# A change to a kernel

A Trainium2 kernel in raw Bass. Each change is traced through the code before it is run; then its result is given, and at the end why.

## The inputs

From the reference program:

~~~python
D_MODEL = 1024
BATCH = 1
SEQ = 512
DEPTH = 1
GRID_W = 64
CTX_LEN = 256
RET_HEADS = 4
RET_QK_DIM = 128
RET_V_DIM = 256
RET_CHUNK = 128
ROPE_THETA = 10000.0
RET_QK_W = RET_HEADS * RET_QK_DIM
RET_V_W = RET_HEADS * RET_V_DIM
SGU_GROUPS = 4
SGU_CHUNK = 128
SGU_WIDTH = 1024
N_EXPERTS = 16
EC_CAPACITY_FACTOR = 2
D_EXPERT = 1024
LN_EPS = 1e-6
DEEPNORM_ALPHA = (2.0 * DEPTH) ** 0.25
DEEPNORM_BETA = (8.0 * DEPTH) ** -0.25
IN_WIDTHS = (RET_QK_W, RET_QK_W, RET_V_W, RET_V_W, SGU_WIDTH, SGU_WIDTH, D_MODEL, D_MODEL)
IN_OFFSETS = tuple(sum(IN_WIDTHS[:i + 1]) for i in range(len(IN_WIDTHS) - 1))
D_IN = sum(IN_WIDTHS)
kernel_name = "hybrid_retention_sgu_ecmoe_dit"
~~~

The reference program's inputs, by name, type and shape:

~~~text
x: float32 [1, 512, 1024]
c: float32 [1, 1024]
ctx: float32 [1, 256, 1024]
c_ctx: float32 [1024]
w_ada: float32 [1, 1024, 6144]
b_ada: float32 [1, 6144]
w_in: float32 [1, 1024, 7168]
b_in: float32 [1, 7168]
ret_decay_f: float32 [1, 4]
ret_decay_b: float32 [1, 4]
ret_gn_w: float32 [1, 1024]
ret_gn_b: float32 [1, 1024]
sgu_ln_w: float32 [1, 1024]
sgu_ln_b: float32 [1, 1024]
sgu_w: float32 [1, 4, 128, 128]
sgu_b: float32 [1, 4, 128]
w_pa: float32 [1, 1024, 1024]
w_pb: float32 [1, 1024, 1024]
w_o: float32 [1, 1024, 1024]
b_o: float32 [1, 1024]
ln1_w: float32 [1, 1024]
ln1_b: float32 [1, 1024]
w_router: float32 [1, 1024, 16]
b_router: float32 [1, 16]
w_gate: float32 [1, 16, 1024, 1024]
w_up: float32 [1, 16, 1024, 1024]
w_down: float32 [1, 16, 1024, 1024]
ln2_w: float32 [1, 1024]
ln2_b: float32 [1, 1024]
~~~

## The kernel

This version passes the check below. Parts that the changes do not touch are left out, as marked.

~~~python
from contextlib import ExitStack
import numpy as np
import concourse.bass as bass
from concourse import mybir
F32 = mybir.dt.float32
F32R = mybir.dt.float32r
ALU = mybir.AluOpType
ACT = mybir.ActivationFunctionType
AX_X = mybir.AxisListType.X
P = 128
BANKS = 8
BANK = 512
# ... lines 13 to 15 left out
DEPTH = 1
ALPHA = (2.0 * DEPTH) ** 0.25
# ... lines 18 to 24 left out
        self.number, self.bank, self.drainer = {}, {}, {}
        self.names, self.turn = [], 0
    def add(self, name, drainer, bank=None, banks=BANKS):
        if bank is None:
            bank = self.turn % banks
            self.turn = bank + 1
        self.number[name] = len(self.names) + 1
        self.bank[name], self.drainer[name] = bank, drainer
        self.names.append(name)
# ... lines 34 to 40 left out
def shape_constants(seq, heads_dim):
# ... lines 42 to 55 left out
    scale = np.float32(heads_dim ** -0.5)
    rope = np.stack([both, turn, both * scale, turn * scale], 1).astype(np.float32)
    return table, np.ascontiguousarray(rope.reshape(seq // P, P, 4, heads_dim))
def mixer_and_experts(nc, t):
    x_d, ctx_d, out_d = t["x"], t["ctx"], t["out"]
    _, SEQ, D = x_d.shape
    CTX = ctx_d.shape[1]
    HEADS = t["ret_decay_f"].shape[1]
    D_IN = t["w_in"].shape[2]
    NE = t["w_gate"].shape[1]
# ... lines 66 to 70 left out
    T, C, K = SEQ // P, CTX // P, D // P
    CAP = CAPACITY_FACTOR * SEQ // NE
    PAIRS = NE // 2
# ... lines 74 to 91 left out
    J = Jobs()
    J.add("cols", "act", banks=7)
    for i in range(T + C):
        for h in range(2):
            J.add(("xT", i, h), "act", banks=7)
    J.add("modrow", "act", bank=7)
    J.add("mod", "dve", bank=6)
    J.turn = 0
    def group_jobs(g):
        who = "act" if g.rstrip("01") in ("g", "pa", "ga", "pb", "gb", "u") else "dve"
        for j in range(4):
            J.add((g, j), who)
        if g in WITH_CTX:
            for j in range(C):
                J.add((g, T + j), who)
    def state_jobs(h):
        J.add(("kv0", h), "act")
        for j in range(T - 1):
            J.add(("kv", h, j), "dve")
        J.add(("sc", h), "dve")
    for g in ("k", "q", "v0", "v1"):
        group_jobs(g)
    J.add(("qT", 0), "act")
    J.add(("kT", 0), "act")
    state_jobs(0)
    for h in range(HEADS):
        if h + 1 < HEADS:
            J.add(("qT", h + 1), "act")
            J.add(("kT", h + 1), "act")
        J.add(("o", h, 0), "act")
        J.add(("o", h, 1), "act")
        if h + 1 < HEADS:
            state_jobs(h + 1)
    for half in range(2):
        group_jobs(f"g{half}")
        for c in range(4 * half, 4 * half + 4):
            J.add(("oT", c), "dve")
    for g in ("pa0", "ga0", "pa1", "ga1"):
        group_jobs(g)
    J.add("swT", "act")
    group_jobs("vs0")
    group_jobs("vs1")
    for half in range(2):
        group_jobs(f"u{half}")
        for c in range(4 * half, 4 * half + 4):
            J.add(("sp", c), "dve")
    for i in range(8):
        J.add(("row", i), "act")
    for g in ("pb0", "gb0", "pb1", "gb1", "wo0", "wo1"):
        group_jobs(g)
# ... lines 142 to 148 stand in the diff
    raw_uses = [("ada", k) for k in range(K)]
    rows_left = [("row", n) for n in range(2 * K)]
    raw_uses += [(ORDER[0], 0), (ORDER[0], 1)]
    for gi, g in enumerate(ORDER):
        if gi + 1 < len(ORDER):
            raw_uses += [(ORDER[gi + 1], 0), (ORDER[gi + 1], 1)]
        for _ in range(ROW_CHUNKS_AFTER.get(g, 0)):
            raw_uses.append(rows_left.pop(0))
    assert not rows_left
    raw_at = {u: n for n, u in enumerate(raw_uses)}
    with ExitStack() as ctx:
        small_at = [SBUF_START]
        def small(name, shape, dt=F32):
            n = int(np.prod(shape[1:])) * 4
            a = nc.alloc_sbuf_tensor_at(name, list(shape), dt, offset=small_at[0])
            small_at[0] += (n + 31) // 32 * 32
            assert small_at[0] <= SBUF_START + AREA
            return a
        def at(kib, name, shape, dt=F32):
            return nc.alloc_sbuf_tensor_at(name, list(shape), dt, offset=place(kib))
# ... lines 169 to 171 left out
        ident_slots = small("ident_slots", [P, P + 64 + 4])
        ident = ident_slots[:, 0:P]
        slot_ramp = ident_slots[:, P:P + 64]
        ramps = ident_slots[:, P + 64:P + 68]
        ones = small("ones", [P, P])
        vec_rows = small("vec_rows", [80, P])
        cols = small("cols", [P, 80])
        c_wide = small("c_wide", [P, K, 32])
        mod = small("mod", [P, 16, 2])
        stats = small("stats", [P, 6, 2, 6])
        moments = small("moments", [P, 6, 2])
        rstd = small("rstd", [P, 6])
        o_stats = small("o_stats", [P, T * HEADS, 6])
        o_moments = small("o_moments", [P, T * HEADS, 2])
        o_rstd = small("o_rstd", [P, T * HEADS])
        v_stats = small("v_stats", [P, T, 2, 6])
        v_moments = small("v_moments", [P, T, 2])
        v_rstd = small("v_rstd", [P, T])
        l_stats = small("l_stats", [P, 3 * T, 2, 6])
        l_moments = small("l_moments", [P, 3 * T, 2])
        l_rstd = small("l_rstd", [P, 3 * T])
        l_nmr = small("l_nmr", [P, 3 * T])
        powers = small("powers", [P, 16])
        decay = small("decay", [P, 2 * HEADS])
        decay_w = small("decay_w", [P, 4, 2 * HEADS])
        log_gamma = small("log_gamma", [P, 2 * HEADS])
        zeta_arg = small("zeta_arg", [P, 6, HEADS])
# ... lines 199 to 205 stand in the diff
        pos_t = small("pos_t", [P, T, NE])
        top8 = small("top8", [NE, 2, 8])
        gate_col = small("gate_col", [P, 1])
        raw = at(8, "raw", [P, RAW, 2048])
        w_hi = at(32, "w_hi", [P, 2, 2048], F32R)
        w_lo = at(48, "w_lo", [P, 2, 2048], F32R)
        h_hi = at(64, "h_hi", [P, K, SEQ], F32R)
        h_lo = at(80, "h_lo", [P, K, SEQ], F32R)
        x_in = at(96, "x_in", [P, T + C, D])
        xn_t = at(120, "xn_t", [P, K, SEQ + CTX])
# ... lines 216 to 218 left out
        h_tmp = at(182, "h_tmp", [P, 2, SEQ + CTX])
# ... lines 220 to 229 left out
        q_t = at(152, "q_t", [P, 2, SEQ])
        k_t = at(156, "k_t", [P, 2, SEQ])
        q_f = at(160, "q_f", [P, 2, SEQ])
        q_b = at(164, "q_b", [P, 2, SEQ])
        kz = at(168, "kz", [P, 2, 2, T - 1, DK])
        kcz = at(140, "kcz", [P, 2, 2, C, DK])
        sm = at(176, "sm", [P, 2, SEQ])
# ... lines 237 to 239 left out
        g_t = at(96, "g_t", [P, K, SEQ])
        r_hi = at(112, "r_hi", [P, K, SEQ], F32R)
        r_lo = at(128, "r_lo", [P, K, SEQ], F32R)
        prod = at(144, "prod", [P, 2, SEQ])
        ya = at(96, "ya", [P, K, SEQ])
        gate_s = at(148, "gate_s", [P, 2, SEQ])
# ... lines 246 to 248 left out
        u_t = at(196, "u_t", [P, 4, SEQ])
# ... lines 250 to 252 left out
        s_hi = at(112, "s_hi", [P, K, SEQ], F32R)
        s_lo = at(128, "s_lo", [P, K, SEQ], F32R)
        pb_s = at(200, "pb_s", [P, 4, SEQ])
        y_hi = at(168, "y_hi", [P, K, SEQ], F32R)
        y_lo = at(184, "y_lo", [P, K, SEQ], F32R)
        xa = at(96, "xa", [P, T, D])
        b_o = at(112, "b_o_s", [P, D])
        ln_rows = at(200, "ln_rows", [P, 2, D])
        ln_tmp = at(144, "ln_tmp", [P, 2, D])
        h2 = at(112, "h2", [P, T, D])
# ... lines 263 to 268 stand in the diff
        rank = at(30, "rank", [NE, SEQ])
        RING = 8
        ring_at = (64, 80, 128, 48, 168, 184, 144, 112)
        ring = [at(kib, f"ring{n}", [P, 2, 2, FE]) for n, kib in enumerate(ring_at)]
        sel = at(24, "sel", [P, T, P], F32R)
        sel_t = at(26, "sel_t", [P, SEQ], F32R)
        silu_s = at(28, "silu_s", [P, FE])
        ye = at(28, "ye", [P, D])
        x_rows = at(160, "x_rows", [P, D])
# ... lines 278 to 292 left out
        router_landed = sem("router_landed")
# ... lines 294 to 300 left out
        ln1_landed = sem("ln1_landed")
        ln2_landed = sem("ln2_landed")
        stored = sem("stored")
        bank_full = sem("bank_full")
        act_drained = sem("act_drained")
        dve_drained = sem("dve_drained")
# ... lines 307 to 319 left out
        exp_in = sem("exp_in")
# ... lines 321 to 334 left out
        w_applied = sem("w_applied")
        b_applied = sem("b_applied")
# ... lines 337 to 340 left out
        h2_copied = sem("h2_copied")
        acc_scaled = sem("acc_scaled")
# ... lines 343 to 353 left out
        drained_by = {"act": act_drained, "dve": dve_drained}
        def wait_full(eng, job):
            eng.wait_ge(bank_full, J.full(job))
        def wait_drained(eng, job):
            eng.wait_ge(drained_by[J.drainer[job]], J.drained(job))
        def bank(job):
            return ps[:, J.bank[job], :]
# ... lines 361 to 374 left out
        vec = nc.vector
        act_e = nc.scalar
# ... lines 377 to 380 left out
        def _(sp):
            w_ada = t["w_ada"][0]
            for n, use in enumerate(raw_uses):
                kind, part = use
                if n >= RAW:
                    was, was_part = raw_uses[n - RAW]
                    if was == "ada":
                        sp.wait_ge(ada_used, was_part + 1)
                    elif was == "row":
                        sp.wait_ge(rows_summed, was_part + 1)
                    else:
                        sp.wait_ge(lo_made, 2 * number_of[was] + was_part + 1)
                slot = raw_slot(use)
                if kind == "ada":
                    sp.dma_start(slot, w_ada[part * P:(part + 1) * P, 0:2 * D]).then_inc(raw_landed[n % RAW], 16)
                elif kind == "row":
                    k, side = part % K, part // K
                    sp.dma_start(slot, w_ada[k * P:(k + 1) * P, 2 * D * (1 + side):2 * D * (2 + side)])\
                        .then_inc(raw_landed[n % RAW], 16)
                else:
                    _, w, first = GROUP_LIST[number_of[kind]]
                    rows = w[part * 4 * P:(part + 1) * 4 * P, first:first + 512].rearrange("(k p) n -> p k n", p=P)
                    sp.dma_start(slot.rearrange("p (k n) -> p k n", k=4), rows).then_inc(raw_landed[n % RAW], 16)
            def load_chunk(i, c):
                pair, m = c // CHUNKS, c % CHUNKS
                for e in range(2):
                    sp.dma_start(ring[c % RING][:, e, :, :], expert_w[m // 4][4 * i + (2 * pair + e), m % 4])\
                        .then_inc(ring_landed[c % RING], 16)
# ... lines 409 to 414 stand in the diff
                    sp.wait_ge(h2_made, T)
                if c == 7:
                    sp.wait_ge(h2_split, T)
                    wait_full(sp, ("h2T", T - 1, 1))
                if c >= RING:
                    sp.wait_ge(chunk_used, c - RING + 1)
                load_chunk(0, c)
            with sp.Fori(1, PAIRS // 2) as i:
                for c in range(2 * CHUNKS):
                    sp.wait_ge(chunk_used, 2 * CHUNKS * i + (c - RING + 1))
                    load_chunk(i, c)
            out_v = out_d.rearrange("b (t p) d -> (b t) p d", p=P)
            for i in range(T):
                if i < T - 1:
                    sp.wait_ge(out_ready, i + 1)
                else:
                    sp.wait_ge(last_ready, 1)
                sp.dma_start(out_v[i], xa[:, i, :]).then_inc(stored, 16)
            sp.wait_ge(stored, 16 * T)
        @block.gpsimd
        def _(pool):
# ... lines 436 to 453 left out
            for j, row in enumerate((t["b_in"][0, OFF_VS:OFF_VS + D], t["sgu_ln_w"][0], t["sgu_ln_b"][0])):
                pool.dma_start(vs_rows[:, j, :], row.partition_broadcast(P)).then_inc(vs_rows_landed, 16)
# ... lines 456 to 465 left out
            pool.dma_start(sgu_b[:, :, :].rearrange("p g q -> p (g q)"),
                           t["sgu_b"][0].rearrange("g q -> (g q)").partition_broadcast(P)).then_inc(sgu_b_landed, 16)
            pool.wait_ge(y_made, K)
            pool.dma_start(xa[:, :, :], x_d[0].rearrange("(t p) d -> p t d", p=P)).then_inc(xa_landed, 16)
            pool.dma_start(b_o[:, :], t["b_o"][0].partition_broadcast(P)).then_inc(b_o_landed, 16)
            for j, row in enumerate((t["ln1_w"][0], t["ln1_b"][0])):
                pool.dma_start(ln_rows[:, j, :], row.partition_broadcast(P)).then_inc(ln1_landed, 16)
            def ln1_rsqrt(i):
                rsqrt(l_rstd[:, 2 * i:2 * i + 1], l_moments[:, 2 * i, 1:2], 1)
            def h2_rsqrt(i):
                rsqrt(l_rstd[:, 2 * i + 1:2 * i + 2], l_moments[:, 2 * i + 1, 1:2], 1)
            def ln1_bias(i):
                pool.wait_ge(w_applied, i + 1)
                pool_e.tensor_tensor(xa[:, i, :], xa[:, i, :], ln_rows[:, 1, :], ALU.add).then_inc(b_applied, 1)
            def h2_shift(i):
# ... lines 481 to 495 stand in the diff
                pool_e.tensor_tensor(h2_lo[:, i, :], h2[:, i, :], h2_hi[:, i, :], ALU.subtract).then_inc(h2_split, 1)
            pool.wait_ge(chunk_used, CHUNKS * PAIRS - RING + 1)
            for j, row in enumerate((t["ln2_w"][0], t["ln2_b"][0])):
                pool.dma_start(ln2_rows[:, j, :], row.partition_broadcast(P)).then_inc(ln2_landed, 16)
            pool.wait_ge(ln2_landed, 32)
            for i in range(T):
                rsqrt(l_rstd[:, 2 * T + i:2 * T + i + 1], l_moments[:, 2 * T + i, 1:2], 1)
                if i >= 1:
                    pool.wait_ge(w_applied, T + i)
                    pool_e.tensor_tensor(xa[:, i - 1, :], xa[:, i - 1, :], ln2_rows[:, 1, :], ALU.add)\
                        .then_inc(out_ready, 1)
        @block.scalar
        def _(act):
# ... lines 509 to 513 left out
            act.dma_start(x_in[:, 0, :], x_d[0, 0:P, :]).then_inc(x_landed[0], 16)
            act.dma_start(ident_slots[:, :], t["shape_table"][:, 0:P + 68]).then_inc(ident_landed, 16)
            for i in range(1, T + C):
                src = x_d[0, i * P:(i + 1) * P, :] if i < T else ctx_d[0, (i - T) * P:(i - T + 1) * P, :]
                act.dma_start(x_in[:, i, :], src).then_inc(x_landed[i], 16)
            act.dma_start(tables[:, :], t["shape_table"][:, P + 68:]).then_inc(tables_landed, 16)
            act.dma_start(decay[:, 0:HEADS], t["ret_decay_f"][0].partition_broadcast(P)).then_inc(decay_landed, 16)
            act.dma_start(decay[:, HEADS:], t["ret_decay_b"][0].partition_broadcast(P)).then_inc(decay_landed, 16)
            act.dma_start(b_row[:, :], t["b_in"][0, 0:OFF_G].partition_broadcast(P)).then_inc(b_row_landed, 16)
# ... lines 523 to 529 stand in the diff
            act_e.activation(cols[:, :], bank("cols")[:, 0:80], ACT.Copy).then_inc(act_drained, 1)
            for i in range(T + C):
                for h in range(2):
                    wait_full(act, ("xT", i, h))
                    act_e.activation(xn_t[:, 4 * h:4 * h + 4, i * P:(i + 1) * P],
                                     bank(("xT", i, h)).rearrange("p (k n) -> p k n", k=4), ACT.Copy)\
                        .then_inc(act_drained, 1)
            def high_part(gi, half):
                use = (ORDER[gi], half)
                wait_raw(act, use)
                wait_weights_free(act, gi, half)
                act_e.activation(w_hi[:, half, :], raw_slot(use), ACT.Copy).then_inc(hi_made, 1)
            wait_full(act, "modrow")
            act_e.activation(mod_t[:, :], bank("modrow"), ACT.Copy).then_inc(act_drained, 1)
            wait_drained(act, "mod")
            wait_drained(act, ("xT", T + C - 1, 1))
            for k in range(K):
                if k >= 2:
                    act.wait_ge(h_split, k - 1)
                for j, (lo, hi) in enumerate(((0, SEQ), (SEQ, SEQ + CTX))):
                    act_e.activation(h_tmp[:, k % 2, lo:hi], xn_t[:, k, lo:hi], ACT.Identity,
                                     scale=mod[:, 8 + k, j:j + 1], bias=mod[:, k, j:j + 1]).then_inc(h_made, 1)
# ... lines 552 to 554 left out
            def exps():
                act.wait_ge(exp_in, 1)
                act_e.activation(decay_w[:, 1, :], decay_w[:, 0, :], ACT.Exp).then_inc(exp_out, 1)
                act.wait_ge(exp_in, 2)
                act_e.activation(zeta[:, :, :], zeta_arg[:, :, :], ACT.Exp).then_inc(exp_out, 1)
                act.wait_ge(tables_landed, 16)
                for s in range(2):
                    for h in range(HEADS):
                        act_e.activation(xi[:, s, h, :], tables[:, (4 + s) * P:(5 + s) * P], ACT.Exp,
                                         scale=log_gamma[:, s * HEADS + h:s * HEADS + h + 1]).then_inc(exp_out, 1)
                for h in range(HEADS):
                    act_e.activation(mask[:, h, :], tables[:, 0:P], ACT.Exp,
                                     scale=log_gamma[:, h:h + 1]).then_inc(exp_out, 1)
                    act_e.activation(o_s[:, 0, h * P:(h + 1) * P], tables[:, P:2 * P], ACT.Exp,
                                     scale=log_gamma[:, HEADS + h:HEADS + h + 1]).then_inc(exp_out, 1)
            def retention():
                def transposed(h):
                    for name, dst in (("qT", q_t), ("kT", k_t)):
                        wait_full(act, (name, h))
                        act_e.activation(dst[:, h % 2, :], bank((name, h)), ACT.Copy).then_inc(act_drained, 1)
                def first_state(h):
                    wait_full(act, ("kv0", h))
                    act_e.activation(state[:, :, 0, :], bank(("kv0", h)).rearrange("p (s v) -> p s v", s=2),
                                     ACT.Copy).then_inc(act_drained, 1)
# ... lines 579 to 581 left out
                for h in range(HEADS):
# ... lines 583 to 586 left out
                    for j in range(2):
                        wait_full(act, ("o", h, j))
                        act_e.activation(o_s[:, 2 * j:2 * j + 2, h * DV:(h + 1) * DV],
                                         bank(("o", h, j)).rearrange("p (n v) -> p n v", n=2),
                                         ACT.Copy).then_inc(act_drained, 1)
# ... lines 592 to 594 left out
            def drain(g):
                half = int(g[-1])
                for j in range(4):
                    c = 4 * half + j
                    wait_full(act, (g, j))
                    if g in ("g0", "g1"):
                        act_e.activation(g_t[:, c, :], bank((g, j)), ACT.Silu,
                                         bias=cols[:, 32 + c:33 + c]).then_inc(act_drained, 1)
                    elif g in ("pa0", "pa1"):
                        act_e.activation(ya[:, c, :], bank((g, j)), ACT.Copy).then_inc(act_drained, 1)
                    elif g in ("pb0", "pb1"):
# ... lines 606 to 609 left out
                        act_e.activation(pb_s[:, j, :], bank((g, j)), ACT.Copy).then_inc(act_drained, 1)
                    elif g in ("u0", "u1"):
                        if half:
                            act.wait_ge(sgu_made, c - 3)
                        act_e.activation(u_t[:, j, :], bank((g, j)), ACT.Gelu_apprx_tanh,
                                         bias=cols[:, 40 + c:41 + c]).then_inc(act_drained, 1)
                    else:
# ... lines 617 to 621 left out
                        act_e.activation(gate_s[:, n % 2, :], bank((g, j)), ACT.Sigmoid,
                                         bias=cols[:, first + c:first + c + 1]).then_inc(act_drained, 1)
            def gelu_vs(half):
                for i in range(T):
                    wait_drained(act, (f"vs{half}", i))
                    v = vs_s[:, i, half * 512:(half + 1) * 512]
                    act_e.activation(v, v, ACT.Gelu_apprx_tanh).then_inc(gelu_done, 1)
            for gi, g in enumerate(ORDER):
                if gi + 1 < len(ORDER):
                    high_part(gi + 1, 0)
                if J.drainer[(g, 0)] == "act":
# ... lines 633 to 639 left out
                if g == "ga1":
                    wait_full(act, "swT")
                    act_e.activation(sw_t[:, :, :], bank("swT").rearrange("p (g q) -> p g q", g=GROUPS),
                                     ACT.Copy).then_inc(act_drained, 1)
                if g in ("vs0", "vs1"):
                    gelu_vs(int(g[-1]))
                if g == "u1":
                    for i in range(8):
                        wait_full(act, ("row", i))
                        act_e.activation(mod_rows[:, i * 512:(i + 1) * 512], bank(("row", i)), ACT.Copy,
                                         bias=1.0 if i in (4, 5) else 0.0).then_inc(act_drained, 1)
            def normalise(n, dst, src):
# ... lines 652 to 676 stand in the diff
                    act.wait_ge(pair_full, full + (1 + h))
                    act_e.activation(x_rows[:, h * 512:(h + 1) * 512], ps[:, 4 + h, :], ACT.Copy)\
                        .then_inc(pair_act, 1)
                for h in range(2):
                    act.wait_ge(pair_full, full + (3 + h))
                    act_e.activation(xs[:, 4 * h:4 * h + 4, :], ps[:, 2 + h, :].rearrange("p (k n) -> p k n", k=4),
                                     ACT.Copy).then_inc(pair_act, 1)
                act.wait_ge(pair_full, full + 5)
                act_e.activation(sel_t[:, :], ps[:, 6, :], ACT.Copy).then_inc(pair_act, 1)
                act.wait_ge(chunk_used, 24 * i + (12 * pair + 4))
                for h in range(2):
                    act_e.activation(silu_s[:, h * 512:(h + 1) * 512], ps[:, h, :], ACT.Silu).then_inc(pair_act, 1)
                for h in range(2):
                    act.wait_ge(pair_full, full + (7 + h))
                    act_e.activation(hid_t[:, 4 * h:4 * h + 4, :], ps[:, 4 + h, :].rearrange("p (k n) -> p k n", k=4),
                                     ACT.Copy).then_inc(pair_act, 1)
                for h in range(2):
                    act.wait_ge(pair_dve, dve_side + (5 + h))
                    act_e.activation(ye_hi[:, h * 512:(h + 1) * 512], ye[:, h * 512:(h + 1) * 512], ACT.Copy)\
# ... lines 696 to 699 left out
            for i in range(T):
                normalise(2 * T + i, xa[:, i, :], xa[:, i, :])
        @block.vector
        def _(dve):
            steps = [0]
            def step(ins):
                steps[0] += 1
                ins.then_inc(dve_step, 1)
                dve.wait_ge(dve_step, steps[0])
            def moments_of(src, st, mo):
# ... lines 710 to 712 left out
                step(ins)
                vec.bn_aggr(mo, st.rearrange("p a b -> p (a b)") if n > 1 else st).then_inc(var_ready, 1)
            groups_of_var = [0]
            def normalise(dst, src, mo, rs):
                groups_of_var[0] += 1
                dve.wait_ge(rstd_ready, groups_of_var[0])
                return vec.tensor_scalar(dst, src, mo[:, 0:1], rs, ALU.subtract, ALU.mult)
            wait_drained(dve, "cols")
            vec.tensor_copy(c_wide[:, :, :].rearrange("p k (x n) -> p k x n", x=2),
                            cols[:, 0:16].rearrange("p (x k) -> p k x", x=2).unsqueeze(3)
                            .broadcast_to([P, K, 2, 16])).then_inc(c_spread, 1)
# ... lines 724 to 731 left out
            step(vec.tensor_scalar(decay_w[:, 2, :], decay[:, :], -1.0, None, ALU.mult))
            vec.tensor_tensor(decay_w[:, 0, :], decay[:, :], decay_w[:, 2, :], ALU.min).then_inc(exp_in, 1)
            def log_gammas():
                dve.wait_ge(exp_out, 1)
                y, s, s2, q = (decay_w[:, j, :] for j in (1, 2, 3, 0))
                step(vec.tensor_scalar(s, y, 2.0, None, ALU.add))
                step(vec.reciprocal(s2, s))
                step(vec.tensor_tensor(s, y, s2, ALU.mult))
                step(vec.tensor_tensor(s2, s, s, ALU.mult))
                step(vec.tensor_scalar(q, s2, 1.0 / 17.0, None, ALU.mult))
                for n in (15, 13, 11, 9, 7, 5, 3):
                    step(vec.scalar_tensor_tensor(q, q, 1.0 / n, s2, ALU.add, ALU.mult))
                step(vec.scalar_tensor_tensor(q, q, 1.0, s, ALU.add, ALU.mult))
                step(vec.tensor_scalar(s, decay[:, :], 0.0, None, ALU.min))
                step(vec.scalar_tensor_tensor(log_gamma[:, :], q, -2.0, s, ALU.mult, ALU.add))
# ... lines 747 to 750 left out
                ins.then_inc(exp_in, 1)
                dve.wait_ge(exp_out, 2)
                for j, s in enumerate((2, 0, 1, 3)):
                    step(vec.tensor_scalar(zeta_ctx[:, j, :], zeta[:, s, :], float(DK) ** -0.5, None, ALU.mult))
            def masks():
                dve.wait_ge(exp_out, 2 + 4 * HEADS)
                back = o_s[:, 0, 0:HEADS * P].rearrange("p (h n) -> p h n", h=HEADS)
                tri_f = tables[:, 2 * P:3 * P].unsqueeze(1).broadcast_to([P, HEADS, P])
                tri_b = tables[:, 3 * P:4 * P].unsqueeze(1).broadcast_to([P, HEADS, P])
                step(vec.tensor_tensor(mask[:, :, :], mask[:, :, :], tri_f, ALU.mult))
                step(vec.tensor_tensor(back, back, tri_b, ALU.mult))
                vec.tensor_tensor(mask[:, :, :], mask[:, :, :], back, ALU.add).then_inc(masks_made, 1)
            wait_full(dve, "mod")
            step(vec.tensor_tensor(mod[:, :, :].rearrange("p (j b) x -> p b j x", b=4),
                                   bank("mod").rearrange("p (b j x n) -> p b j x n", b=4, j=4, x=2)[:, :, :, :, 0],
                                   cols[:, 16:32].rearrange("p (j b) -> p b j", b=4).unsqueeze(3)
                                   .broadcast_to([P, 4, 4, 2]), ALU.add))
            vec.tensor_scalar(mod[:, 8:16, :], mod[:, 8:16, :], 1.0, None, ALU.add).then_inc(dve_drained, 1)
            def low_part(gi, half):
# ... lines 770 to 773 left out
                vec.tensor_tensor(w_lo[:, half, :], raw_slot(use), w_hi[:, half, :], ALU.subtract).then_inc(lo_made, 1)
# ... lines 775 to 787 left out
            def add_bias(g):
                dve.wait_ge(b_row_landed, 16)
                for j in range(T + (C if g in WITH_CTX else 0)):
# ... lines 791 to 800 left out
                    vec.tensor_tensor(dst, bank((g, j)), row, ALU.add).then_inc(dve_drained, 1)
# ... lines 802 to 829 left out
            def retention():
# ... lines 831 to 837 left out
                def states(h):
                    wait_drained(dve, ("kv0", h))
                    for j in range(T - 1):
# ... lines 841 to 847 left out
                        ins.then_inc(dve_drained, 1)
                    wait_full(dve, ("sc", h))
                    vec.tensor_tensor(sm[:, h % 2, :].rearrange("p (n l) -> p n l", n=T),
                                      bank(("sc", h)).rearrange("p (n l) -> p n l", n=T),
                                      mask[:, h, :].unsqueeze(1).broadcast_to([P, T, P]), ALU.mult)\
                        .then_inc(dve_drained, 1)
# ... lines 854 to 879 left out
            def gated_retention(c):
# ... lines 881 to 883 left out
                vec.tensor_scalar(prod[:, c % 2, :], bank(("oT", c)), cols[:, 64 + c:65 + c], cols[:, 72 + c:73 + c],
                                  ALU.mult, ALU.add).then_inc(dve_drained, 1)
# ... lines 886 to 906 left out
            def vs_biased(half):
                dve.wait_ge(vs_rows_landed, 48)
                for i in range(T):
                    wait_full(dve, (f"vs{half}", i))
                    vec.tensor_tensor(vs_s[:, i, half * 512:(half + 1) * 512], bank((f"vs{half}", i)),
                                      vs_rows[:, 0, half * 512:(half + 1) * 512], ALU.add).then_inc(dve_drained, 1)
# ... lines 913 to 921 left out
            def gated_spatial(c):
# ... lines 923 to 926 left out
                wait_full(dve, ("sp", c))
                vec.tensor_tensor(prod[:, c % 2, :].rearrange("p (n l) -> p n l", n=T),
                                  bank(("sp", c)).rearrange("p (n l) -> p n l", n=T),
                                  sgu_b[:, c // 2, :].unsqueeze(1).broadcast_to([P, T, P]), ALU.add)\
                    .then_inc(dve_drained, 1)
                wait_drained(dve, ("sp", c))
                wait_drained(dve, (f"u{c // 4}", c % 4))
                step(vec.tensor_tensor(prod[:, c % 2, :], prod[:, c % 2, :], u_t[:, c % 4, :], ALU.mult))
                split(s_hi[:, c, :], s_lo[:, c, :], prod[:, c % 2, :]).then_inc(sgu_made, 1)
            def mixed(half):
                for j in range(4):
# ... lines 938 to 942 left out
                    step(vec.tensor_tensor(prod[:, c % 2, :], pb_s[:, j, :], gate_s[:, c % 2, :], ALU.mult))
                    step(vec.tensor_tensor(prod[:, c % 2, :], prod[:, c % 2, :], ya[:, c, :], ALU.add))
                    vec.tensor_copy(y_hi[:, c, :], prod[:, c % 2, :]).then_inc(gated, 1)
                    dve.wait_ge(gated, K + c + 1)
                    vec.tensor_tensor(y_lo[:, c, :], prod[:, c % 2, :], y_hi[:, c, :], ALU.subtract).then_inc(y_made, 1)
            def residual():
                dve.wait_ge(b_o_landed, 16)
                wait_drained(dve, ("row", 7))
                step(vec.tensor_tensor(b_o[:, :], b_o[:, :], mod_rows[:, 0:D], ALU.mult))
                dve.wait_ge(xa_landed, 16)
                for i in range(T):
                    ins = vec.scalar_tensor_tensor(xa[:, i, :], xa[:, i, :], ALPHA, b_o[:, :], ALU.mult, ALU.add)
                step(ins)
            def mixed_out(g, i):
# ... lines 957 to 959 left out
                vec.tensor_tensor(ln_tmp[:, i % 2, cut], bank((g, i)), mod_rows[:, cut], ALU.mult)\
                    .then_inc(dve_drained, 1)
                wait_drained(dve, (g, i))
                step(vec.tensor_tensor(xa[:, i, cut], xa[:, i, cut], ln_tmp[:, i % 2, cut], ALU.add))
            def ln_stats(n, src):
                moments_of(src, l_stats[:, n, :, :], l_moments[:, n, :])
            def ln_bias(n):
                groups_of_var[0] += 1
                dve.wait_ge(rstd_ready, groups_of_var[0])
                vec.scalar_tensor_tensor(l_nmr[:, n:n + 1], l_moments[:, n, 0:1], -1.0, l_rstd[:, n:n + 1],
                                         ALU.mult, ALU.mult).then_inc(nmr_made, 1)
            def ln1_scaled(i):
                dve.wait_ge(ln1_landed, 32)
                dve.wait_ge(normed, LATE.index(2 * i) + 1)
                vec.tensor_tensor(xa[:, i, :], xa[:, i, :], ln_rows[:, 0, :], ALU.mult).then_inc(w_applied, 1)
            def h2_scaled(i):
                dve.wait_ge(normed, LATE.index(2 * i + 1) + 1)
                vec.tensor_tensor(h2[:, i, :], h2[:, i, :], mod_rows[:, 2 * D:3 * D], ALU.mult).then_inc(sc_applied, 1)
            for gi, g in enumerate(ORDER):
# ... lines 979 to 1008 left out
                if g in ("g0", "g1"):
                    for c in range(4 * int(g[1]), 4 * int(g[1]) + 4):
                        gated_retention(c)
                if g in ROW_CHUNKS_AFTER:
                    row_chunks(4 * list(ROW_CHUNKS_AFTER).index(g), 4)
                if g == "vs1":
                    vs_normalised()
                if g in ("u0", "u1"):
                    for c in range(4 * int(g[1]), 4 * int(g[1]) + 4):
# ... lines 1018 to 1045 stand in the diff
            vec.tensor_tensor(aff[:, :, :], logits[:, :, :], soft[:, 2, :].unsqueeze(2).broadcast_to([P, T, NE]),
                              ALU.mult).then_inc(exp_in, 1)
            wait_drained(dve, "affT")
            for n in range(CAP // 8):
                src = aff_t if n == 0 else work
                step(vec.max(top8[:, n % 2, :], src[:, :]))
                step(vec.match_replace(work[:, :], top8[:, n % 2, :], src[:, :], -1.0))
            step(vec.tensor_scalar(picked[:, :], work[:, :], 0.0, None, ALU.is_lt))
            step(vec.tensor_tensor_scan(rank[:, :], picked[:, :], picked[:, :], 0.0, ALU.add, ALU.max))
            step(vec.tensor_tensor(rank[:, :], rank[:, :], picked[:, :], ALU.mult))
            vec.tensor_scalar(rank[:, :], rank[:, :], -1.0, None, ALU.add).then_inc(exp_in, 1)
            wait_full(dve, "posT")
            vec.tensor_copy(pos_t[:, :, :], bank("posT")[:, 0:T * NE].rearrange("p (t e) -> p t e", t=T))\
                .then_inc(dve_drained, 1)
            wait_drained(dve, "posT")
            dve.wait_ge(acc_scaled, T)
            def expert_outputs(i, pair):
                full, own, act_side = 32 * i + 16 * pair, 32 * i + 16 * pair, 22 * i + 11 * pair
                vec.tensor_tensor(sel[:, :, :].rearrange("p t (j s) -> p t j s", j=2),
                                  slot_ramp.unsqueeze(1).unsqueeze(1).broadcast_to([P, T, 2, CAP]),
                                  pos_t[:, :, bass.ds(4 * i + 2 * pair, 2)].unsqueeze(3).broadcast_to([P, T, 2, CAP]),
# ... lines 1067 to 1083 left out
                for h in range(2):
                    cut = slice(h * 512, (h + 1) * 512)
                    dve.wait_ge(pair_act, act_side + (10 + h))
                    vec.tensor_tensor(ye_lo[:, cut], ye[:, cut], ye_hi[:, cut], ALU.subtract).then_inc(pair_dve, 1)
            def add_outputs(i, pair, s):
                dst = xa[:, s // 2, (s % 2) * 512:(s % 2 + 1) * 512]
# ... lines 1090 to 1100 left out
            def ln2_scaled(i):
                dve.wait_ge(normed, 2 * T + i + 1)
                return vec.tensor_tensor(xa[:, i, :], xa[:, i, :], ln2_rows[:, 0, :], ALU.mult)
            dve.wait_ge(ln2_landed, 32)
            for i in range(T + 1):
# ... lines 1106 to 1109 left out
                if i >= 1:
                    ln_bias(2 * T + i - 1)
                if i < T:
                    ln_stats(2 * T + i, xa[:, i, :])
                if 1 <= i < T:
                    ln2_scaled(i - 1).then_inc(w_applied, 1)
            step(ln2_scaled(T - 1))
            vec.tensor_tensor(xa[:, T - 1, :], xa[:, T - 1, :], ln2_rows[:, 1, :], ALU.add).then_inc(last_ready, 1)
        @block.tensor
        def _(pe):
            mm, flip = nc.tensor.matmul, nc.tensor.transpose
            def begin(job):
                if J.before(job):
                    wait_drained(pe, J.before(job))
# ... lines 1124 to 1126 left out
            begin("cols")
            flip(bank("cols")[:, 0:80], vec_rows[:, :], ident[0:80, 0:80]).then_inc(bank_full, 1)
            wait_drained(pe, "cols")
            pe.wait_ge(c_spread, 1)
            def modulation(k):
                wait_raw(pe, ("ada", k))
                w = raw_slot(("ada", k))
                for c in range(4):
                    ins = mm(bank("modrow")[32 * c:32 * c + 32, :], c_wide[:, k, :], w[:, c * 512:(c + 1) * 512],
# ... lines 1136 to 1138 left out
            for i in range(T + C):
                pe.wait_ge(x_normed, i + 1)
                for h in range(2):
# ... lines 1142 to 1145 left out
                    ins.then_inc(bank_full, 1)
# ... lines 1147 to 1150 left out
            pe.nop().then_inc(bank_full, 1)
# ... lines 1152 to 1155 left out
            ins.then_inc(bank_full, 1)
# ... lines 1157 to 1161 left out
            def group(g, hi, lo, ready=None):
                gi = number_of[g]
                jobs = [(g, j) for j in range(4 + (C if g in WITH_CTX else 0))]
                for half in range(2):
                    pe.wait_ge(lo_made, 2 * gi + half + 1)
                    for kk in range(4):
# ... lines 1168 to 1171 left out
                        for j, job in enumerate(jobs):
# ... lines 1173 to 1184 left out
                            if k == K - 1:
                                ins.then_inc(bank_full, 1)
# ... lines 1187 to 1195 left out
            def turn_heads(h):
                for name, src in (("qT", q_s), ("kT", k_s)):
# ... lines 1198 to 1200 left out
                    ins.then_inc(bank_full, 1)
            def states(h):
# ... lines 1203 to 1210 left out
                ins.then_inc(bank_full, 1)
                for j in range(T - 1):
# ... lines 1213 to 1215 left out
                    mm(o[:, DV:2 * DV], kz[:, h % 2, 1, T - 2 - j, :], v_s[:, T - 1 - j, cut],
                       start=True, stop=True).then_inc(bank_full, 1)
# ... lines 1218 to 1222 left out
                ins.then_inc(bank_full, 1)
            def outputs(h):
                wait_drained(pe, ("sc", h))
                pe.wait_ge(q_made, h + 1)
                for j in range(2):
                    begin(("o", h, j))
                    for n in (2 * j, 2 * j + 1):
                        o = bank(("o", h, j))[:, (n % 2) * DV:(n % 2 + 1) * DV]
                        cut = slice(n * P, (n + 1) * P)
                        mm(o, sm[:, h % 2, cut], v_s[:, n, h * DV:(h + 1) * DV], start=True, stop=False)
                        mm(o, q_f[:, h % 2, cut], state[:, 0, n, :], start=False, stop=False)
                        ins = mm(o, q_b[:, h % 2, cut], state[:, 1, T - 1 - n, :], start=False, stop=True)
                    ins.then_inc(bank_full, 1)
# ... lines 1236 to 1243 left out
            for half in range(2):
                group(f"g{half}", h_hi, h_lo)
                pe.wait_ge(o_normed, 1)
                for c in range(4 * half, 4 * half + 4):
                    begin(("oT", c))
                    for n in range(T):
                        ins = flip(bank(("oT", c))[:, n * P:(n + 1) * P], o_s[:, n, c * P:(c + 1) * P], ident)
                    ins.then_inc(bank_full, 1)
# ... lines 1252 to 1257 left out
            begin("swT")
            pe.wait_ge(sw_landed, 16)
            for g in range(GROUPS):
                ins = flip(bank("swT")[:, g * P:(g + 1) * P], sw_in[:, g, :], ident)
            ins.then_inc(bank_full, 1)
            group("vs0", h_hi, h_lo)
            group("vs1", h_hi, h_lo)
            for half in range(2):
# ... lines 1266 to 1269 left out
                for c in range(4 * half, 4 * half + 4):
                    begin(("sp", c))
                    for n in range(T):
                        ins = mm(bank(("sp", c))[:, n * P:(n + 1) * P], vs_s[:, n, c * P:(c + 1) * P],
                                 sw_t[:, c // 2, :], start=True, stop=True)
                    ins.then_inc(bank_full, 1)
# ... lines 1276 to 1278 left out
            for i in range(8):
                begin(("row", i))
                mm(bank(("row", i)), ones[:, :], mod_rows[:, i * 512:(i + 1) * 512], start=True, stop=True)\
                    .then_inc(bank_full, 1)
# ... lines 1283 to 1297 left out
            for j in range(T):
                begin(("wo0", j))
# ... lines 1300 to 1304 left out
            for j in range(T):
                out_tile("wo0", j, 1).then_inc(bank_full, 1)
            pe.wait_ge(lo_made, 2 * number_of["wo1"] + 1)
            for j, half in ((0, 0), (1, 0), (0, 1), (1, 1), (2, 0), (2, 1), (3, 0), (3, 1)):
                if half == 0:
                    begin(("wo1", j))
                    out_tile("wo1", j, 0)
                else:
                    pe.wait_ge(lo_made, 2 * number_of["wo1"] + 2)
                    out_tile("wo1", j, 1).then_inc(bank_full, 1)
            pe.wait_ge(router_landed, 32)
            for i in range(T):
                pe.wait_ge(h2_made, i + 1)
                for h in range(2):
                    begin(("h2T", i, h))
                    for k in range(4):
                        ins = flip(bank(("h2T", i, h))[:, k * P:(k + 1) * P],
# ... lines 1322 to 1339 stand in the diff
            pe.wait_ge(h2_split, T)
            def pair_of_experts(i, pair):
                dve_side, act_side = 32 * i + 16 * pair, 22 * i + 11 * pair
                pe.wait_ge(pair_dve, dve_side + 1)
                for h in range(2):
                    for n in range(T):
                        for part in (h2_hi, h2_lo):
                            ins = mm(ps[:, 4 + h, :], sel[:, n, :], part[:, n, h * 512:(h + 1) * 512],
                                     start=(n == 0 and part is h2_hi), stop=(n == T - 1 and part is h2_lo))
                    ins.then_inc(pair_full, 1)
                for h in range(2):
                    pe.wait_ge(pair_act, act_side + (1 + h))
                    for k in range(4 * h, 4 * h + 4):
                        ins = flip(ps[:, 2 + h, (k % 4) * P:(k % 4 + 1) * P], x_rows[:, k * P:(k + 1) * P], ident)
                    ins.then_inc(pair_full, 1)
                for n in range(T):
                    ins = flip(ps[:, 6, n * P:(n + 1) * P], sel[:, n, :].bitcast(F32), ident)
                ins.then_inc(pair_full, 1)
                for n in range(T):
                    ins = mm(ps[:, 7, 0:2], sel[:, n, :].bitcast(F32), aff[:, n, bass.ds(4 * i + 2 * pair, 2)],
                             start=(n == 0), stop=(n == T - 1))
                ins.then_inc(pair_full, 1)
                def expert_product(first_chunk, first_bank, operand, ready):
                    for c in range(first_chunk, first_chunk + 4):
                        g = CHUNKS * pair + c
                        pe.wait_ge(ring_landed[g % RING], 96 * i + 32 * (g // RING + 1))
                        for kk in range(2):
# ... lines 1367 to 1369 left out
                            for f in range(2):
                                for e in range(2):
                                    ins = mm(ps[e * CAP:(e + 1) * CAP, first_bank + f, :],
# ... lines 1373 to 1378 left out
                for h in range(2):
                    pe.wait_ge(pair_dve, dve_side + (3 + h))
                    for k in range(4 * h, 4 * h + 4):
                        ins = flip(ps[:, 4 + h, (k % 4) * P:(k % 4 + 1) * P], hid[:, k * P:(k + 1) * P], ident)
# ... lines 1383 to 1385 left out
                for s in range(8):
# ... lines 1387 to 1391 left out
                    mm(ps[:, SCATTER_BANK[s], :], sel_t[:, n * P:(n + 1) * P], ye_hi[:, h * 512:(h + 1) * 512],
                       start=True, stop=False)
                    mm(ps[:, SCATTER_BANK[s], :], sel_t[:, n * P:(n + 1) * P], ye_lo[:, h * 512:(h + 1) * 512],
# ... lines 1395 to 1398 left out
_INS = ["x", "c", "ctx", "c_ctx", "w_ada", "b_ada", "w_in", "b_in", "ret_decay_f", "ret_decay_b", "ret_gn_w",
        "ret_gn_b", "sgu_ln_w", "sgu_ln_b", "sgu_w", "sgu_b", "w_pa", "w_pb", "w_o", "b_o", "ln1_w", "ln1_b",
        "w_router", "b_router", "w_gate", "w_up", "w_down", "ln2_w", "ln2_b"]
# ... lines 1402 to 1419 left out
~~~

## The check

Each version is built for the chip and then run in the instruction-level simulator with its race detector on. The run must end, and the outputs must be finite and agree with the reference within bounds. A version can fail by a data race, a semaphore race, a deadlock, NaN or inf, wrong values, a read of memory that it has not written, or a refusal by the build. The simulator fills memory that was never written with NaN and refuses most reads of bytes that still belong to an earlier tile.

## Change 1, to the kernel above

~~~diff
--- before.py
+++ after.py
@@ -142,7 +142,8 @@
     for i in range(T):
         for h in range(2):
             J.add(("h2T", i, h), "act")
-        J.add(("lg", i), "dve")
+        J.add(("lg", i), "act")
+    J.add("lgT", "dve")
     J.add("affT", "act")
     J.add("posT", "dve")
     RAW = 3
@@ -199,7 +200,7 @@
         zeta = small("zeta", [P, 6, HEADS])
         zeta_ctx = small("zeta_ctx", [P, 4, HEADS])
         w_router = small("w_router_s", [P, K, NE])
-        b_router = small("b_router_s", [P, NE])
+        b_router = small("b_router_s", [NE, 1])
         logits = small("logits", [P, T, NE])
         aff = small("aff", [P, T, NE])
         soft = small("soft", [P, 3, T])
@@ -263,6 +264,7 @@
         h2_hi = at(8, "h2_hi", [P, T, D], F32R)
         h2_lo = at(32, "h2_lo", [P, T, D], F32R)
         h2_t = at(24, "h2_t", [P, 2, K, P])
+        logits_t = at(204, "logits_t", [NE, SEQ])
         aff_t = at(24, "aff_t", [NE, SEQ])
         work = at(26, "work", [NE, SEQ])
         picked = at(28, "picked", [NE, SEQ])
@@ -409,6 +411,7 @@
             for c in range(2 * CHUNKS):
                 if c == 0:
                     wait_full(sp, ("gb1", 3))
+                    sp.wait_ge(ln1_landed, 32)
                 if c == 3:
                     wait_full(sp, ("wo1", 3))
                 if c == 6:
@@ -481,15 +484,15 @@
                 pool.wait_ge(sc_applied, i + 1)
                 pool_e.tensor_tensor(h2[:, i, :], h2[:, i, :], mod_rows[:, D:2 * D], ALU.add).then_inc(h2_made, 1)
             pool.wait_ge(ln1_landed, 32)
-            for i in range(T + 1):
+            for i in range(T + 2):
                 if i < T:
                     ln1_rsqrt(i)
-                if i >= 1:
+                if 1 <= i <= T:
                     h2_rsqrt(i - 1)
+                if i >= 2:
+                    h2_shift(i - 2)
                 if i < T:
                     ln1_bias(i)
-                if i >= 1:
-                    h2_shift(i - 1)
             wait_full(pool, ("wo1", 3))
             for i in range(T):
                 pool.wait_ge(h2_copied, i + 1)
@@ -523,7 +526,7 @@
             act.dma_start(rope[:, :, :, :].rearrange("p t a d -> p t (a d)"),
                           t["rope"].rearrange("t p a d -> p t (a d)")).then_inc(rope_landed, 16)
             act.dma_start(w_router[:, :, :], t["w_router"][0].rearrange("(k p) e -> p k e", p=P)).then_inc(router_landed, 16)
-            act.dma_start(b_router[:, :], t["b_router"][0].partition_broadcast(P)).then_inc(router_landed, 16)
+            act.dma_start(b_router[:, :], t["b_router"].rearrange("o e -> e o")).then_inc(router_landed, 16)
             act.wait_ge(vec_landed, 16 * len(pieces))
             act_e.activation(vec_rows[0:16, :], vec_rows[0:16, :], ACT.Silu).then_inc(silu_c, 1)
             wait_full(act, "cols")
@@ -652,25 +655,31 @@
                 act.wait_ge(nmr_made, LATE.index(n) + 1)
                 act_e.activation(dst, src, ACT.Identity, scale=l_rstd[:, n:n + 1], bias=l_nmr[:, n:n + 1])\
                     .then_inc(normed, 1)
-            def router_operand(i):
+            def router_logits(i):
                 for h in range(2):
                     wait_full(act, ("h2T", i, h))
                     act_e.activation(h2_t[:, i % 2, 4 * h:4 * h + 4, :],
                                      bank(("h2T", i, h)).rearrange("p (k n) -> p k n", k=4), ACT.Copy)\
                         .then_inc(act_drained, 1)
-                act_e.activation(h2_hi[:, i, :], h2[:, i, :], ACT.Copy).then_inc(h2_copied, 1)
-                act_e.activation(xa[:, i, :], xa[:, i, :], ACT.Copy, scale=ALPHA).then_inc(acc_scaled, 1)
-            for i in range(T + 2):
+                wait_full(act, ("lg", i))
+                act_e.activation(logits_t[:, i * P:(i + 1) * P], bank(("lg", i))[0:NE, 0:P], ACT.Identity,
+                                 bias=b_router[:, :]).then_inc(act_drained, 1)
+            act.wait_ge(router_landed, 32)
+            for i in range(T + 3):
                 if i < T:
                     normalise(2 * i, xa[:, i, :], xa[:, i, :])
                 if 1 <= i <= T:
                     normalise(2 * i - 1, h2[:, i - 1, :], xa[:, i - 1, :])
-                if i >= 2:
-                    router_operand(i - 2)
-            act.wait_ge(exp_in, 3)
+                if i >= 3:
+                    router_logits(i - 3)
+            wait_drained(act, "lgT")
             act_e.activation(logits[:, :, :], logits[:, :, :], ACT.Exp).then_inc(exp_out, 1)
             wait_full(act, "affT")
             act_e.activation(aff_t[:, :], bank("affT")[0:NE, :], ACT.Copy).then_inc(act_drained, 1)
+            for i in range(T):
+                act_e.activation(h2_hi[:, i, :], h2[:, i, :], ACT.Copy).then_inc(h2_copied, 1)
+            for i in range(T):
+                act_e.activation(xa[:, i, :], xa[:, i, :], ACT.Copy, scale=ALPHA).then_inc(acc_scaled, 1)
             def pair_of_experts(i, pair):
                 full, dve_side = 32 * i + 16 * pair, 32 * i + 16 * pair
                 for h in range(2):
@@ -1018,28 +1027,26 @@
                         gated_spatial(c)
                 if g == "wo0":
                     mixed_out(g, T - 1)
-            for i in range(T + 1):
+            for i in range(T + 2):
                 if i < T:
                     mixed_out("wo1", i)
                     ln_stats(2 * i, xa[:, i, :])
-                if i >= 1:
+                if 1 <= i <= T:
                     dve.wait_ge(b_applied, i)
                     ln_stats(2 * i - 1, xa[:, i - 1, :])
                 if i < T:
                     ln_bias(2 * i)
+                if i >= 2:
+                    h2_scaled(i - 2)
+                if 1 <= i <= T:
+                    ln_bias(2 * i - 1)
+                if i < T:
                     ln1_scaled(i)
-                if i >= 1:
-                    ln_bias(2 * i - 1)
-                    h2_scaled(i - 1)
-            dve.wait_ge(router_landed, 32)
-            for i in range(T):
-                wait_full(dve, ("lg", i))
-                vec.tensor_tensor(logits[:, i, :], bank(("lg", i))[:, 0:NE], b_router[:, :], ALU.add)\
-                    .then_inc(dve_drained, 1)
-            wait_drained(dve, ("lg", T - 1))
-            step(vec.tensor_reduce(soft[:, 0, :], logits[:, :, :], AX_X, ALU.max))
-            vec.tensor_tensor(logits[:, :, :], logits[:, :, :], soft[:, 0, :].unsqueeze(2).broadcast_to([P, T, NE]),
-                              ALU.subtract).then_inc(exp_in, 1)
+            wait_full(dve, "lgT")
+            lg = bank("lgT")[:, 0:T * NE].rearrange("p (t e) -> p t e", t=T)
+            step(vec.tensor_reduce(soft[:, 0, :], lg, AX_X, ALU.max))
+            vec.tensor_tensor(logits[:, :, :], lg, soft[:, 0, :].unsqueeze(2).broadcast_to([P, T, NE]),
+                              ALU.subtract).then_inc(dve_drained, 1)
             dve.wait_ge(exp_out, 3 + 4 * HEADS)
             step(vec.tensor_reduce(soft[:, 1, :], logits[:, :, :], AX_X, ALU.add))
             step(vec.reciprocal(soft[:, 2, :], soft[:, 1, :]))
@@ -1322,18 +1329,24 @@
                                    h2[:, i, (4 * h + k) * P:(4 * h + k + 1) * P], ident)
                     ins.then_inc(bank_full, 1)
                 begin(("lg", i))
-                wait_drained(pe, ("h2T", i, 1))
                 for k in range(K):
-                    ins = mm(bank(("lg", i))[:, 0:NE], h2_t[:, i % 2, k, :], w_router[:, k, :],
+                    if k % 4 == 0:
+                        wait_drained(pe, ("h2T", i, k // 4))
+                    ins = mm(bank(("lg", i))[0:NE, 0:P], w_router[:, k, :], h2_t[:, i % 2, k, :],
                              start=(k == 0), stop=(k == K - 1))
                 ins.then_inc(bank_full, 1)
+            begin("lgT")
+            for i in range(T):
+                wait_drained(pe, ("lg", i))
+                ins = flip(bank("lgT")[:, i * NE:(i + 1) * NE], logits_t[:, i * P:(i + 1) * P], ident[0:NE, 0:NE])
+            ins.then_inc(bank_full, 1)
             begin("affT")
-            pe.wait_ge(exp_in, 4)
+            pe.wait_ge(exp_in, 3)
             for i in range(T):
                 ins = mm(bank("affT")[0:NE, i * P:(i + 1) * P], aff[:, i, :], ident, start=True, stop=True)
             ins.then_inc(bank_full, 1)
             begin("posT")
-            pe.wait_ge(exp_in, 5)
+            pe.wait_ge(exp_in, 4)
             for i in range(T):
                 ins = flip(bank("posT")[:, i * NE:(i + 1) * NE], rank[:, i * P:(i + 1) * P], ident[0:NE, 0:NE])
             ins.then_inc(bank_full, 1)
~~~

### Trace

1. Hunks in order.
 - Jobs: ("lg", i) changes drainer to act; a dve job "lgT" is added before "affT".
 - b_router shrinks to [NE, 1].
 - logits_t is new, at(204), [NE, SEQ].
 - SP: one wait on ln1_landed before ring chunk 0.
 - Pool: the loop has T + 2 trips, and h2_shift(i-2) comes before ln1_bias(i).
 - The b_router DMA now goes through "o e -> e o".
 - ACT: router_logits replaces router_operand and starts at trip 3; the copies to h2_hi and the ALPHA scaling of xa move after affT; exp_in 3 becomes a drain wait.
 - DVE: h2_scaled goes two trips late, ln1_scaled goes last, and the softmax reads PSUM lgT.
 - PE: the router product is swapped, lgT is transposed back, and the exp_in thresholds fall by one.

2. Job order. J lists h2T(i,0), h2T(i,1), lg(i) for each i, then lgT, affT, posT. PE issues them in that order. ACT increments act_drained as h2T, h2T, lg for each i, then affT. DVE increments dve_drained once for lgT and once for posT. The counts match the list.

3. exp_in. Two increments come from the decay part. The aff product makes 3 and the rank line makes 4. PE waits for 3 before affT and 4 before posT. The softmax subtraction now increments dve_drained, and ACT waits with `wait_drained(act, "lgT")`. The Exp is still increment 3 + 4*HEADS of exp_out. These agree.

4. Can the reordered loops deadlock? The definition of LATE is left out. The ACT order is 0, 2, 1, 4, 3, 6, 5, 7, unchanged by the diff, and the ln_bias order on DVE is the same.
 - Trip 0: DVE runs stats 0, bias 0, then ln1_scaled(0) after normed 1. Pool runs rsqrt 0, then ln1_bias(0), giving b_applied 1.
 - Trip 2: DVE runs stats 4, waits b_applied 2 (pool trip 1), runs stats 3 and bias 4, then h2_scaled(0), which needs the normed count of group 1, made by ACT in trip 1. Then come bias 3 and ln1_scaled(2). Pool runs rsqrt 4, rsqrt 3, h2_shift(0) on sc_applied 1, then ln1_bias(2) on w_applied 3. No circle.
 - Trip 3: ACT runs groups 6 and 5, then router_logits(0), which needs h2_made 1 from pool trip 2.
 - Trip 4: DVE waits b_applied 4, from pool trip 3, which needs w_applied 4 and so normed for group 6. ACT made that before router_logits(0).
 - Last: pool trip 5 runs h2_shift(3) on sc_applied 4 from DVE trip 5; ACT trip 6 runs router_logits(3) on h2_made 4.
 Everything advances.

5. Shapes of the new operands. The stationary w_router[:, k, :] is [128, 16] and the moving h2_t[:, i%2, k, :] is [128, 128], so the output is [16, 128], written to bank [0:16, 0:128]. The first product has start, which clears the bits for that bank and quadrant. ACT reads PSUM partitions 0 to 15 with a [16, 1] bias and writes SBUF. The flip takes [16, 128] with a 16x16 identity to [128, 16]. The softmax tensor_tensor has one PSUM tensor and one SBUF tensor, within the limit of one PSUM input. The DMA fills 16 values; two router DMAs still give 32, awaited by both ACT and PE.

6. Is h2_t overwritten too early? router_logits(2) writes slot 0 after ACT itself passed the wait for lg(0) full in router_logits(0), so the product has finished reading. The halves wait h2T(i,0) at k = 0 and h2T(i,1) at k = 4, matching the copies of 4h to 4h+4. aff_t at 24 overlaps h2_t, but it is written after affT full, which follows every router product.

7. Who else owns the bytes of logits_t? It has 512 fp32 per partition, 2 KiB: KiB 204 to 206 on partitions 0 to 15. `ln_rows = at(200, "ln_rows", [P, 2, D])` has 2 × 4 KiB: row 0 at 200 to 204, row 1 at 204 to 208. The body of place is left out, but both names go through the same function and the neighbouring buffers tile linearly (y_lo 184 to 200, then ln_rows). So logits_t lies on ln_rows[:, 1, 0:512]. Its first writer is ACT in router_logits(0), bytes of columns 0 to 127. The readers of row 1 are the four ln1_bias(i) instructions on pool: `xa[:, i, :], ln_rows[:, 1, :], ALU.add`.

8. Is the last reader, ln1_bias(3), ordered before the first write? Go back over every wait ACT has passed by router_logits(0) in trip 3.
 - normalise(6) waits nmr_made for ln_bias(6), in DVE trip 3.
 - normalise(5) waits for ln_bias(5). DVE passed b_applied 3 before stats 5, so ln1_bias(0), (1) and (2) are finished. ln_bias(5) comes before ln1_scaled(3) in DVE trip 3, so even w_applied 4 is not implied.
 - wait_full for h2T(0,0), h2T(0,1) and lg(0): PE needed h2_made 1, from h2_shift(0) in pool trip 2, ahead of ln1_bias(2).
 - begin for those jobs: they come right after wo1's four and wo0's four jobs. With eight banks, lg(0) waits at most for the drain of a wo0 job, which DVE did before this loop.
 - PE needed h2T's ACT drains, which are ACT's own.
 None of these follows b_applied 4.

9. Could anything else force it? ACT next meets b_applied 4 through normalise(7), in trip 4: stats 7 waits `dve.wait_ge(b_applied, i)` with i = 4. That is after router_logits(0). So router_logits(1) to (3) are safe and router_logits(0) is not. Pool's ln1_bias(3) waits w_applied 4, and that chain needs normed of group 6, nothing later from ACT. The write and the read are unordered in both directions, on different engines. If the write lands first, ln1_b is replaced by logits in partitions 0 to 15 for token tile 3.

10. The moved copies. h2_hi at 8 to 24 is written after the wo1 jobs are full, hence after the raw slots were read. Pool waits h2_copied i+1 before the subtraction. The scaling of xa follows the normalise of groups 0 to 7 on ACT and is awaited by DVE through acc_scaled T. Ring 7 at 112 lies on h2, but SP waits h2_split T, and that implies h2_copied. The SP wait on ln1_landed only delays loads, and pool issues those loads independently. These hold.

11. Weighing. Waits, counts and shapes hold, and no circle was found. The overlap of logits_t with the ln1_b row is real, and the missing order between pool's ln1_bias(3) and ACT's first logits_t write does not depend on timing, so a race detector that goes by ordering should report it. Wrong values would need the write to win in time and come second. The forecast is a data race in SBUF at KiB 204.

Verdict before the run: it fails with a data race (chance of passing: 7 in 100).

### Result

The version failed with a data race.

~~~text
RaceCondition: Single-core race (core 0)
WRITE(logits_t_140) without proper synchronization with prior op READ(ln_rows_134) which is Pool instruction #64, but this WRITE is only synchronized with Pool instructions through #62.
Prior Instruction I-684 :  PL TensorTensor wait:S[w_applied]>=4 out=[dt.float32@xa_132_set+3072:[[4096, 128], [1, 1024]]] in=[dt.float32@xa_132_set+3072:[[4096, 128], [1, 1024]], dt.float32@ln_rows_134_set+1024:[[2048, 128], [1, 1024]]] op=AluOpType.add  update:S[b_applied]++1
Current Instruction I-1161 : ACT Activation wait:S[bank_full]>=165 out=[dt.float32@logits_t_140_set:[[512, 16], [1, 128]]] in=[dt.float32@banks_set+2560:[[4096, 16], [1, 128]], dt.float32@b_router_s_76_set:[[1, 16], [1, 1]], 1, 0] func=ActivationFunctionType.Identity  update:S[act_drained]++1
~~~

## Trying a fix

Steps 7 to 9 found this: Pool #64, on `w_applied` 4, is ln1_bias(3) reading `ln_rows` row 1; ACT I-1161 is the first `logits_t` write, covered only to Pool #62. ACT must wait for `b_applied` T before that write, which keeps the buffer where it is.

~~~diff
--- before.py
+++ after.py
@@ -663,4 +663,5 @@
                         .then_inc(act_drained, 1)
                 wait_full(act, ("lg", i))
+                act.wait_ge(b_applied, T)
                 act_e.activation(logits_t[:, i * P:(i + 1) * P], bank(("lg", i))[0:NE, 0:P], ACT.Identity,
                                  bias=b_router[:, :]).then_inc(act_drained, 1)
~~~

The fourth `b_applied` increment completes ln1_bias(3), so every read of row 1 precedes the write. The new wait closes no circle: ln1_bias(3) needs `w_applied` 4, hence group 6, which ACT normalises before router_logits(0), and h2_shift(1) needs only earlier groups. No later increment of `b_applied` is printed. The remaining risk is a second fault in the moved copies or swapped product that the race hid. Chance of passing: 88 in 100.

The patched version passed the check.

The run confirms that `act.wait_ge(b_applied, T)` orders the write after the read; the patched version was not run on a chip. It cures the fault. It gives up the overlap of the first `logits_t` write with the last `ln1_bias`; in `router_logits(1)` to `(3)` the wait is already met. Starting `router_logits` at `i >= 4`, with `i - 4` as its argument and the loop extended to `T + 4` trips, would also bring the order, through `normalise(7)` (not run).

## Why change 1 failed

A write over another tensor's bytes must be ordered after the last reader of those bytes. The rule comes from the code and the race report. Before the change, no printed line put router logits on `ln_rows`: `logits` had bytes of its own.

A chip is exposed too: the Trainium skill's page "Trainium Architecture — The Big Picture" calls unsynced access by independent engines a real hazard. If the write lands first, token tile 3 adds logits instead of ln1_b in partitions 0 to 15, columns 0 to 127 (not run).

The trace in hindsight. The forecast was right. Steps 7 to 9 decided it, and they hold: the overlap, the missing b_applied 4 before `router_logits(0)`, and the first guarantee in trip 4 through `normalise(7)`. The message confirms the pair and the direction. Step 7 assumed that `place`, left out, is linear; the reported pair settles that overlap. Step 4 rested on the left-out LATE, and step 8 on the left-out `J.before`; bank 5 for lg(0) (`banks_set+2560`, 2560/512) fits its count. The pass of the patched version settles in the simulator that the changed counts, loop order and operand shapes hold.

To carry over. When a new buffer is placed on a dead one's address and loops are skewed across engines, find the old buffer's last reader and the exact semaphore value that the first writer has already been guaranteed, trip by trip.
